# A change to a kernel

A Trainium2 kernel in raw Bass. Each change is traced through the code before it is run; then its result is given, and at the end why.

## The inputs

From the reference program:

~~~python
D_MODEL = 1024
BATCH = 1
SEQ = 512
DEPTH = 2
GRID_W = 64
CTX_LEN = 256
D_MIX = D_MODEL
GROUP_W = D_MIX // 4
HEAD_DIM = 64
NA_HEADS = GROUP_W // HEAD_DIM
NA_WIN_ROWS = 8
NA_WIN_COLS = 16
CONV_CH = GROUP_W
CONV_K = 31
GQA_Q_HEADS = GROUP_W // HEAD_DIM
GQA_KV_HEADS = GQA_Q_HEADS // 2
DIFF_HEADS = 4
DIFF_QK_DIM = GROUP_W // (2 * DIFF_HEADS)
DIFF_V_DIM = 2 * DIFF_QK_DIM
N_EXPERTS = 16
D_EXPERT = D_MODEL
EC_CAPACITY_FACTOR = 2
Q_BLOCK = 128
ROPE_BASE = 10000.0
EPS = 1e-6
IN_SPLITS = (
    NA_HEADS * HEAD_DIM, NA_HEADS * HEAD_DIM, NA_HEADS * HEAD_DIM,
    2 * CONV_CH,
    GQA_Q_HEADS * HEAD_DIM, GQA_KV_HEADS * HEAD_DIM, GQA_KV_HEADS * HEAD_DIM,
    2 * DIFF_HEADS * DIFF_QK_DIM, 2 * DIFF_HEADS * DIFF_QK_DIM, DIFF_HEADS * DIFF_V_DIM,
)
D_IN = sum(IN_SPLITS)
IN_OFFSETS = tuple(int(v) for v in np.cumsum(IN_SPLITS)[:-1])
kernel_name = "hybrid_parallel_group_diffusion_block"
~~~

The reference program's inputs, by name, type and shape:

~~~text
x: float32 [1, 512, 1024]
c: float32 [1, 1024]
ctx: float32 [1, 256, 1024]
c_ctx: float32 [1024]
norm1_g: float32 [2, 1024]
w_mod: float32 [2, 1024, 6144]
b_mod: float32 [2, 6144]
w_in: float32 [2, 1024, 2560]
na_rpb: float32 [2, 4, 15, 31]
conv_dw_w: float32 [2, 31, 256]
conv_dw_b: float32 [2, 256]
conv_ln_g: float32 [2, 256]
conv_ln_b: float32 [2, 256]
conv_pw_w: float32 [2, 256, 256]
conv_pw_b: float32 [2, 256]
gqa_qn_g: float32 [2, 64]
gqa_kn_g: float32 [2, 64]
diff_lq1: float32 [2, 32]
diff_lk1: float32 [2, 32]
diff_lq2: float32 [2, 32]
diff_lk2: float32 [2, 32]
diff_norm_g: float32 [2, 64]
w_out: float32 [2, 1024, 1024]
norm2_g: float32 [2, 1024]
w_router: float32 [2, 1024, 16]
w_gate: float32 [2, 16, 1024, 1024]
w_up: float32 [2, 16, 1024, 1024]
w_down: float32 [2, 16, 1024, 1024]
final_g: float32 [1024]
~~~

## The kernel

This version passes the check below. Parts that the changes do not touch are left out, as marked.

~~~python
from contextlib import ExitStack
import math
import numpy as np
import concourse.bass as bass
from concourse import mybir
F32 = mybir.dt.float32
I32 = mybir.dt.int32
U32 = mybir.dt.uint32
ALU = mybir.AluOpType
ACT = mybir.ActivationFunctionType
AX = mybir.AxisListType
P = 128
D = 1024
KD = D // P
LAT, CTX = 512, 256
TOK = LAT + CTX
TL, TC = LAT // P, CTX // P
LAYERS = 2
GRID_W, ROWS = 64, LAT // 64
WIN_R, WIN_C = 8, 16
TAPS = 31
HALO = TAPS // 2
HD = 64
DQ = 32
E = 16
CAP_L, CAP_C = 2 * LAT // E, 2 * CTX // E
EPS = 1e-6
RING = 4
BLK = 512
MOD_BLOCKS = 6 * D // BLK
IN_BLOCKS = 5
OUT_BLOCKS = D // BLK
PAIRS = E // 2
LAM_INIT = [0.8 - 0.6 * math.exp(-0.3 * l) for l in range(LAYERS)]
NEG = -1.0e30
SMALL = {}
# ... lines 37 to 42 left out
SMALL_N = _at
NA_COLS = ((0, 32), (0, 48), (16, 48), (32, 32))
NA_KEYS = [(ROWS * c0, ROWS * cn) for c0, cn in NA_COLS]
NA_TABLE = (0, 256, 256, 640)
MASK_N = 112
CONST = {}
# ... lines 49 to 53 left out
CONST_N = _at
QK_AT = 0
V_AT = QK_AT + 11 * TOK
WORK_AT = V_AT + 6 * 640
ZW = TOK + 4 * HALO
ACCW = ZW - 2 * HALO
TH_AT = WORK_AT
Z_AT = TH_AT + 2 * TOK
PW_AT = Z_AT + 2 * ZW
ACC_AT = PW_AT + 2 * 256
TAB_AT = ACC_AT + max(2 * ACCW, TOK + 2 * LAT)
TA_AT = TAB_AT + 4 * LAT
TB_AT = TA_AT + TOK
BIAS_DR = 14
N_EX, N_PT = 8, 2
PT_AT = WORK_AT
EX_AT = PT_AT + N_PT * 2 * TOK
MODT_AT = EX_AT + 4 * TOK
MODC_AT = EX_AT + N_EX * TOK
UTOK_AT = 0
XT_AT = 4 * D
XC_AT = XT_AT + D
IOTA_AT = XC_AT
SL_AT = IOTA_AT + LAT
AHEAD_AT = UTOK_AT + 6 * D
HE_AT = AHEAD_AT + 2 * KD * BLK
XE_AT = HE_AT + 3 * KD * 64
HTOK_AT = XE_AT + 2 * KD * 192
LG_AT = HTOK_AT
WRK_AT = LG_AT + 6 * E
VAL_AT = WRK_AT + LAT
RK_AT = VAL_AT + 64
RT_AT = RK_AT + 4 * P
YL_AT = HTOK_AT + 3 * 512
SLOT_AT = YL_AT + D
NINTH_AT = HE_AT
TK = 48
ARENA = max(MODC_AT + 512, TB_AT + TOK, SLOT_AT + 128)
assert HE_AT <= EX_AT and RT_AT + 256 <= YL_AT
def program(nc, a, out):
    ctx = ExitStack()
    with ctx:
        def sb(name, shape):
            return ctx.enter_context(nc.sbuf_tensor(name, shape, F32))
# ... lines 98 to 106 left out
        mod = sb("mod", [P, LAYERS, 48, 2])
# ... lines 108 to 111 left out
        sums = sb("sums", [P, 16])
        rsum = sb("rsum", [P, 16])
        rows_l = ctx.enter_context(nc.sbuf_tensor("rows_l", [P, PAIRS], I32))
        rows_c = ctx.enter_context(nc.sbuf_tensor("rows_c", [64, PAIRS], I32))
        add_l = ctx.enter_context(nc.sbuf_tensor("add_l", [64, E], I32))
        add_c = ctx.enter_context(nc.sbuf_tensor("add_c", [32, E], I32))
        ranks = ctx.enter_context(nc.sbuf_tensor("ranks", [TK, 64], U32))
        mx6 = sb("mx6", [P, 8])
        ps = ctx.enter_context(nc.psum_tensor("ps", [P, 8, 512], F32))
        y_rows = nc.dram_tensor("y_rows", [TOK, D], F32, kind="Internal").ap()
        u_rows = nc.dram_tensor("u_rows", [TOK, D], F32, kind="Internal").ap()
        def view(at, *shape, parts=P):
            n = int(np.prod(shape))
            v = arena[0:parts, at:at + n]
            if len(shape) == 2:
                v = v.rearrange("p (a b) -> p a b", b=shape[1])
            if len(shape) == 3:
                v = v.rearrange("p (a b c) -> p a b c", b=shape[1], c=shape[2])
            return v
        def sm(l, name):
            lo, hi = SMALL[name]
            return small[:, l, lo:hi]
        def cst(name, parts=P):
            lo, hi = CONST[name]
            return const[0:parts, lo:hi]
        psf = ps[:, :, :].rearrange("p b n -> p (b n)")
        def bank2(b, n=TOK):
            return psf[:, 512 * b:512 * b + n]
# ... lines 140 to 167 left out
        MOD_TOK = {"start": [view(EX_AT + 3 * TOK + i * 256, 256) for i in range(4)], "in": [view(TA_AT, 256), view(TB_AT, 256)],
# ... lines 169 to 172 left out
        HE_L = (HE_AT, NINTH_AT + KD * BLK)
# ... lines 174 to 177 left out
        filled = [ctx.enter_context(nc.semaphore(f"filled{s}")) for s in range(9)]
        used = [ctx.enter_context(nc.semaphore(f"used{s}")) for s in range(9)]
        names = ("loaded x_loaded stored cond_tanh cond_done mod_mm mod_cp mod_pk mod_ev self0 gain_done lam_dot lam_exp fin_mm fin_sq "
                 "fin_root fin_rinv fin_out y_zero iota_ld y_back e_addl e_addc").split()
        sig = {n: ctx.enter_context(nc.semaphore(n)) for n in names}
        SINCE = {}
        for names_, n_ in (("n1_sq n1_mm n2_sq o_mm o_ev", 8), ("n2_add", 6), ("n2_mm", 1), ("n1_pre n1_u n2_pre n2_u", 16), ("t_mm t_ev", 15),
# ... lines 185 to 188 left out
            for n in names_.split():
                SINCE[n] = n_
                sig[n, 0] = sig[n, 1] = ctx.enter_context(nc.semaphore(n))
        def since(n, l):
            return l * SINCE[n]
        per_layer = "tap e_clear u_st e_s e_g e_xmm e_xev e_gu e_tanh e_h e_dn e_y e_sc e_acc self".split()
        for n in ("e_ht", "e_hev", "e_cgu"):
            sig[n] = ctx.enter_context(nc.semaphore(n))
        at_sem = {n: ctx.enter_context(nc.semaphore("at_" + n))
                  for n in "s_mm s_max s_exp s_rec p_norm t_mm t_act t_dve o_mm o_ev self s_half".split()}
        for l in range(LAYERS):
            for n in per_layer:
                sig[n, l] = ctx.enter_context(nc.semaphore(f"{n}_{l}"))
        def parts_of(l, second=False):
            both = [(0, LAT, 0), (LAT, CTX, 1)]
            return both[:1] if (l and second) else both
        IN_ORDER = (1, 2, 0, 3, 4)
        MOD_C = MOD_BLOCKS
        STREAM = [("mod", m) for m in range(4)] + [("in", 0, 0)] + [("mod", m) for m in (4, 5)]
# ... lines 208 to 210 left out
        STREAMS = [STREAM, [("in", 1, b) for b in range(IN_BLOCKS)] + [("bias", 1)] + [("out", 1, b) for b in range(OUT_BLOCKS)]]
        EXP_SLOTS = ((2, 3, 6, 7, 1, 4, 5, 0) * 10 + (2, 3, 6, 1, 4, 5, 0) * 2 + (2, 3), (0, 4, 5, 2, 3, 1, 8, 6, 7))
        SLOTS = [[0, 1, 2, 3] * 3 + [0, 1, 2, 3, 0, 2, 3, 0, 2, 3, 1, 4, 5, 0, 2, 3, 1, 4, 5, 0], [0, 2, 3, 1, 0, 2, 3, 1]]
        at, n_at = {}, 0
# ... lines 215 to 221 left out
        FILLS = KD + KD // 2
        FILLS_AT = ((), (0, 1), (2, 3), (4, 5), (6, 7, 8), (9, 10, 11))
# ... lines 224 to 233 left out
        T_TILES = [("nq", 0, 0, 0), ("nq", 0, 1, 1), ("k", 0, 2, 2), ("k", 0, 3, 3),
# ... lines 235 to 237 left out
        V_COLS = [(1, 0, 256, 0), (3, 128, 128, 256), (4, 256, 256, 384)]
        def values(i):
            return [("v", i, t) for t in range(TL + TC)]
        v = values(0)
        P_STEPS = [("blk", 0), v[0], v[1], ("mod", 4), v[2], ("pick", 4), v[3], ("mod", 5), v[4], ("pick", 5), v[5],
# ... lines 243 to 251 left out
        MOD_N, MOD_R, MOD_G = range(13, 15), range(15, 21), range(21, 2 * MOD_BLOCKS)
        UT_FIRST = 4
        def place(kind, i):
            return max(n for n, x in enumerate([x for x in P_STEPS if x[0] == kind]) if x[1] == i)
        def t_width(l, kind):
            return TOK if (l == 0 or kind == "k") else LAT
        HN_BANK = (4, 4, 6)
        HN = [(4, "q"), (5, "q"), (6, "k")]
        ROPE = [(7, "swap16", 2), (8, "swap16", 2), (9, "swap16", 2), (10, "swap16", 2),
                (4, "swap32", 0), (5, "swap32", 0), (6, "swap32", 0)]
        A_PAIRS = (("G", 0), ("D", 0), ("D", 1), ("G", 1), ("N", 0), ("D", 2), ("D", 3), ("N", 1))
        QUAD_OUT = (4, 6, 5, 0, 7, 1)
        def sources(kind, g):
            if kind == "D":
                r = 64 * (g % 2)
                return 7 + g // 2, 9 + g // 2, ((r, 32), (r + 32, 32)), (384 + 64 * g,)
            if kind == "G":
                return 4 + g, 6, ((0, 64), (64, 64)), (256, 320)
            return g, 2 + g, ((0, 64), (64, 64)), (128 * g, 128 * g + 64)
        class Attention:
            pass
        def key_tiles(pair):
            kind, _, where, t = pair
            if where == "ctx":
                return [4, 5]
            if kind == "N":
                k0, kn = NA_KEYS[t]
                return [*range(k0 // P, (k0 + kn) // P), 4, 5]
            return list(range(6))
        def keys(pair):
            return P * len(key_tiles(pair))
        def quad_tiles(at_l, q):
            return key_tiles(at_l.pairs[at_l.heads[at_l.quads[q][0]][0]])
        A, totals = [], dict(pairs=0, units=0, recs=0, heads=0, fills=0, by_act=0, by_dve=0, quads=0, own=0, lat=0)
        for l in range(LAYERS):
            at_l = Attention()
            at_l.base = dict(totals)
            tiles = [("lat", t) for t in range(TL)] + [("ctx", t) for t in range(TC if l == 0 else 0)]
# ... lines 290 to 306 left out
            totals["recs"] += n
            totals["heads"] += len(at_l.heads)
            totals["fills"] += len(at_l.fills)
            totals["quads"] += len(at_l.quads)
            for owner, key in (("ACT", "by_act"), ("DVE", "by_dve")):
                totals[key] += sum(f[2] == owner for f in at_l.fills)
            A.append(at_l)
        def evacuated(at_l, f):
            return tuple(at_l.base[key] + sum(x[2] == owner for x in at_l.fills[:f + 1])
                         for owner, key in (("ACT", "by_act"), ("DVE", "by_dve")))
        def turned_last(at_l, h):
            q = h // 2
            return at_l.fills_of[q][0] + (len(quad_tiles(at_l, q)) * (1 + h % 2) - 1) // 4
        def unit_psum(where, i):
            return psf[:, TOK * i:TOK * i + TOK] if where == "lat" else psf[:, 512 * i:512 * i + CTX]
        def bias_table(l):
            return slots[slot_of[at["bias", l]]].rearrange("p k n -> p (k n)")[:, 0:4 * BIAS_DR * GRID_W]
        def pair_at(x):
            return 4.0 / 3.0 * x
        def fill_at(f):
            q, j, _ = f
            return pair_at(q) + 4.0 / 9.0 * j
        def mod_bank(m):
            return 2 + m if m < 4 else 6 + m % 2
        MOD_LATE = range(8, 13)
        MOD_FILL = range(8, 12)
        def late_bank(i):
            return 5 + i % 2 if MOD_LATE[i] in MOD_FILL else 2
        block = ctx.enter_context(nc.Block())
        @block.sync
        def _(sp):
            sp.dma_start(cond[:], a["cond"]).then_inc(sig["loaded"], 16)
            sp.dma_start(const[:], a["const"]).then_inc(sig["loaded"], 16)
            sp.dma_start(small[:], a["small"]).then_inc(sig["loaded"], 16)
            def fill(n, src):
                s = slot_of[n]
                if turn_of[n]:
                    sp.wait_ge(used[s], turn_of[n])
                dst = slots[s]
                if n == at["bias", 0] or n == at["bias", 1]:
                    dst = dst.rearrange("p k n -> p (k n)")[:, 0:4 * BIAS_DR * GRID_W]
                sp.dma_start(dst, src).then_inc(filled[s], 16)
            sp.dma_start(h[:], a["x"]).then_inc(sig["x_loaded"], 16)
            for l in range(LAYERS):
# ... lines 351 to 361 left out
                for j in range(12 * PAIRS):
# ... lines 363 to 369 left out
                    elif j < 9 and s == 6:
                        sp.wait_ge(sig["u_st", l], 16 * (TL + (TC if l == 0 else 0)))
                    elif j < 9 and s == 7:
                        sp.wait_ge(sig["ut_ev", l], since("ut_ev", l) + 2 * (TL + (TC if l == 0 else 0)))
                    fill(at["exp", l] + j, a["w_exp"][l, j // 12, j % 12])
            for k in range(KD):
# ... lines 376 to 379 left out
        def _(pe):
            def ready(n):
                pe.wait_ge(filled[slot_of[n]], 16 * (turn_of[n] + 1))
                return slots[slot_of[n]]
            def release(held):
                if held:
                    n, sem, count = held
                    pe.wait_ge(sem, count)
                    pe.sem_inc(used[slot_of[n]], 1)
            owed = []
            def pay():
                while owed:
                    release(owed.pop(0))
            def mod_products(m, bank):
                w = ready(at["mod", m])
                if m == MOD_LATE[-1]:
                    pe.wait_ge(sig["mod_ev"], m)
                elif m >= MOD_R[2]:
                    pe.wait_ge(sig["mod_cp"], m - 1)
                elif m >= 4:
                    pe.wait_ge(sig["mod_ev"], m - 1)
                for k in range(KD):
                    for c in range(2):
# ... lines 403 to 408 left out
                owed.append((at["mod", m], sig["mod_mm"], m + 1))
            def mod_pick(m, bank, tok, c0=256):
                pe.wait_ge(sig["mod_cp"], m + 1)
                for x in range(2):
                    mm = pe.matmul(ps[:, bank, c0 + 4 * x:c0 + 4 + 4 * x], tok[:, P * x:P * x + P], cst("pick"),
                                   start=True, stop=True)
                mm.then_inc(sig["mod_pk"], 1)
            def modulation(ms):
                for m in ms:
                    mod_products(m, mod_bank(m))
                    if m > ms[0]:
                        mod_pick(m - 1, mod_bank(m - 1), MOD_TOK["start"][(m - 1) % 4])
                pay()
                mod_pick(ms[-1], mod_bank(ms[-1]), MOD_TOK["start"][ms[-1] % 4])
            def norm_sum(which, l, parts, ks=range(KD)):
                for k in ks:
                    pe.wait_ge(sig[which + "_sq", l], since(which + "_sq", l) + k + 1)
                    for t0, n, c in parts:
                        mm = pe.matmul(ps[:, c, 0:n], cst("ones_d"), ex[:, k % 2, t0:t0 + n],
                                       start=k == 0, stop=k == KD - 1)
                    mm.then_inc(sig[which + "_mm", l], 1)
            def final_sum(k):
                pe.wait_ge(sig["fin_sq"], k + 1)
                pe.matmul(ps[:, 0, :], cst("ones_d"), ex[:, k % 2, 0:LAT], start=k == 0,
                          stop=k == KD - 1).then_inc(sig["fin_mm"], 1)
            pe.wait_ge(sig["loaded"], 48)
            for l in range(LAYERS):
# ... lines 436 to 444 left out
                for step in P_STEPS:
# ... lines 446 to 532 left out
                    elif what == "rope":
                        i = step[1]
                        tile, perm, _ = ROPE[i]
                        if i < 2:
                            pe.wait_ge(sig["t_ev", l], since("t_ev", l) + len(T_TILES))
                        else:
                            pe.wait_ge(sig["rp_done", l], since("rp_done", l) + i - 1)
# ... lines 540 to 542 left out
                                  stop=True).then_inc(sig["rp_mm", l], 1)
                pay()
                release(now)
                pe.wait_ge(sig["hn_root", l], since("hn_root", l) + 3)
                pe.wait_ge(sig["v_ev", l], since("v_ev", l) + nv)
                pe.wait_ge(sig["rp_add", l], since("rp_add", l) + 7)
                if l == 0:
                    pe.wait_ge(sig["mod_ev"], MOD_LATE[0])
                at_l, s, s0 = A[l], at_sem, A[l].base
                steps = [(p - 0.57, "scores", p) for p in range(len(at_l.pairs))]
                steps += [(fill_at(f) + 2.54, "turn", i) for i, f in enumerate(at_l.fills)]
                steps += [(pair_at(q) + 4.8, "values", q) for q in range(len(at_l.quads))]
                if l == 0:
                    steps += [(x - 0.45 - 0.07 * (x == 3), "mod", x) for x in range(4)] + [(34.8, "mod", 4)]
                    steps += [(x + 0.45 + 0.15 * (x == 3), "pick", x) for x in range(4)] + [(35.8, "pick", 4)]
                for _, what, i in sorted(steps):
                    if what == "scores":
                        kind, g, where, t = at_l.pairs[i]
                        qt, kt, rows, _ = sources(kind, g)
                        if i:
                            pe.wait_ge(s["s_max"], s0["units"] + 2 * i)
                        q0 = P * t if where == "lat" else LAT + P * t
                        if where == "lat" and kind == "N":
                            k0, kn = NA_KEYS[t]
                            cuts = [(0, LAT, TOK, LAT), (1, k0, k0 + kn, 2 * LAT), (0, k0, k0 + kn, 0), (1, LAT, TOK, TOK)]
                        elif where == "lat":
                            cuts = [(0, LAT, TOK, LAT), (1, CTX, TOK, 2 * LAT), (0, 0, LAT, 0), (1, 0, CTX, TOK)]
                        else:
                            cuts = [(0, LAT, TOK, 0), (1, LAT, TOK, 512)]
                        for n, (x, k0, k1, c0) in enumerate(cuts):
                            r0, rn = rows[x]
                            if n == 3:
                                pe.wait_ge(s["s_half"], s0["lat"] + i + 1)
                            mm = pe.matmul(psf[:, c0:c0 + k1 - k0], qk[r0:r0 + rn, qt, q0:q0 + P], qk[r0:r0 + rn, kt, k0:k1],
                                           start=True, stop=True, tile_position=(r0, 0))
                            if n == 0 and where == "lat":
                                mm.then_inc(s["s_half"], 1)
                        mm.then_inc(s["s_mm"], 1)
                    elif what == "turn":
                        q, j, _ = at_l.fills[i]
                        h0, (where, _), _ = at_l.quads[q]
                        if i >= 4:
                            owner = at_l.fills[i - 4][2]
                            done = evacuated(at_l, i - 4)
                            pe.wait_ge(s["t_act" if owner == "ACT" else "t_dve"], done[0 if owner == "ACT" else 1])
                        if l == 0 and i in (2, 3):
                            pe.wait_ge(sig["mod_ev"], MOD_FILL[i] + 1)
                        n = len(quad_tiles(at_l, q))
                        blocks_ = range(4 * j, min(4 * j + 4, 2 * n))
# ... lines 592 to 597 left out
                    elif what == "values":
# ... lines 599 to 605 left out
                        for x, kt in enumerate(ktiles):
                            for e in range(2):
# ... lines 608 to 610 left out
                                mm = pe.matmul(ps[64 * e:64 * e + 64, 7, 0:P], val[:, kt, v0:v0 + HD], pt[:, i % N_PT, c0:c0 + P],
                                               start=x == 0, stop=x == len(ktiles) - 1, tile_position=(0, 64 * e))
                        mm.then_inc(s["o_mm"], 1)
                    elif what == "mod":
                        mod_products(MOD_LATE[i], late_bank(i))
                    elif what == "pick":
                        pay()
                        mod_pick(MOD_LATE[i], late_bank(i), MOD_TOK["context"][i % 2])
                pay()
                pe.wait_ge(s["o_ev"], s0["quads"] + len(at_l.quads))
                wp = parts_of(0)[:2 - l]
                if l == 0:
                    pe.wait_ge(sig["mod_ev"], MOD_N[0])
                for i in range(2):
                    pe.wait_ge(sig["dn_sq", l], since("dn_sq", l) + i + 1)
                    for t0, n, c in wp:
                        mm = pe.matmul(ps[:, 2 * i + c, 0:n], cst("ones_h"), ex[:, i, t0:t0 + n], start=True, stop=True)
                    mm.then_inc(sig["dn_mm", l], 1)
                pe.wait_ge(sig["c_y", l], since("c_y", l) + 1)
                def out_products(i, ks):
                    for k in ks:
                        for t0, n, c in wp:
                            mm = pe.matmul(ps[:, 4 + 2 * (i % 2) + c, 0:n], w[:, k, P * (i % 4):P * (i % 4) + P],
                                           u[:, k, t0:t0 + n], start=k == 0, stop=k == KD - 1)
                    return mm
                for i in range(KD):
                    blk, ct = i // 4, i % 4
                    if ct == 0:
                        w = ready(at["out", l, blk])
                    if i == 0:
                        out_products(0, range(6))
                        out_products(1, range(6))
                        pe.wait_ge(sig["dn_done", l], since("dn_done", l) + 2)
                    if i >= 2:
                        pe.wait_ge(sig["o_ev", l], since("o_ev", l) + i - 1)
                    mm = out_products(i, range(6 if i < 2 else 0, KD))
                    mm.then_inc(sig["o_mm", l], 1)
                    pay()
                    if ct == 3:
                        owed.append((at["out", l, blk], sig["o_mm", l], since("o_mm", l) + i + 1))
                pay()
                pe.wait_ge(sig["n2_add", l], since("n2_add", l) + KD - 2)
                for t0, n, c in wp:
# ... lines 654 to 682 left out
                if l == 0:
                    pe.wait_ge(sig["mod_ev"], MOD_R[0])
                for x in range(2 * nt):
                    if x == UT_FIRST:
# ... lines 687 to 697 left out
                XW = 192 if both else P
# ... lines 699 to 711 left out
                if both:
# ... lines 713 to 717 left out
                    mod_pick(MOD_G[-1], 4, MOD_TOK["out"][MOD_G[-1] % 2], 8 * (MOD_G[-1] - MOD_G[0]))
                pe.wait_ge(sig["mod_cp"], 2 * MOD_BLOCKS)
                xe, he, h_tok = xe_of[l], he_of[l], h_tok_of[l]
                def gather(buf, cnt, groups=range(4)):
                    pe.wait_ge(sig["e_g", l], (cnt + 1) * (32 if both else 16))
                    for g0 in groups[::2]:
                        pe.wait_ge(sig["e_xev", l], cnt * 4 + g0)
                        for y in range(4):
                            d0, bank, c0 = P * (2 * g0 + y), 6 + y // 2, XW * (y % 2)
                            mm = pe.transpose(ps[:, bank, c0:c0 + P], xt[:, d0:d0 + P], cst("ident"))
                        for y in range(4 if both else 0):
                            d0, bank, c0 = P * (2 * g0 + y), 6 + y // 2, XW * (y % 2) + P
                            mm = pe.transpose(ps[:, bank, c0:c0 + 64], xc[0:64, d0:d0 + P], cst("ident", 64)[:, 0:64])
                        mm.then_inc(sig["e_xmm", l], 2)
                NI = 3 if both else 2
                DN = 3 * 2 if both else 2 * 2
# ... lines 734 to 756 left out
                def y_fill(n):
                    if n == 0:
                        pe.wait_ge(sig["y_back"], 16 * (TL + TC))
                        pe.wait_ge(sig["e_xev", l], 4 * PAIRS)
                    if n >= 2:
                        pe.wait_ge(sig["e_acc", l], n - 1)
                    for x in range(4):
                        dt, t = (n, x) if n < KD else (2 * (n - KD) + x // 2, TL + x % 2)
                        mm = pe.transpose(ps[:, 6 + n % 2, P * x:P * x + P], y_back[:, t, P * dt:P * dt + P], cst("ident"))
                    mm.then_inc(sig["e_sc", l], 1)
                gather(0, 0)
                pe.wait_ge(sig["r_slot", l], since("r_slot", l) + 1)
                pe.wait_ge(sig["mod_ev"], 2 * MOD_BLOCKS)
                for pp in range(PAIRS // 2):
                    for half_p in range(2):
# ... lines 772 to 776 left out
                        def tokens(k, i):
                            x0 = (0, 64, 128, 160)[i]
                            return xe[buf][:, k, x0:x0 + (64 if i < 2 else 32)]
                        def hidden(k, i):
                            return he[i][:, k, :] if i < 2 else he[2][:, k, 32 * (i - 2):32 * (i - 2) + 32]
                        def transpose_h(i):
                            pe.wait_ge(sig["e_h", l], pp * (2 * NI) + NI * half_p + i + 1)
                            for q in range(4):
                                mm = pe.transpose(ps[:, 2 * i, P * q:P * q + P], h_tok[i][:, P * q:P * q + P], cst("ident"))
                            mm.then_inc(sig["e_ht"], 1)
# ... lines 787 to 864 left out
        def _(act):
            act.wait_ge(sig["loaded"], 48)
            act.activation(cond_t[:], cond[:], ACT.Tanh, scale=0.5).then_inc(sig["cond_tanh"], 1)
            def mod_copy(m, bank, tok):
                act.wait_ge(sig["mod_mm"], m + 1)
                act.activation(tok, ps[:, bank, 0:256], ACT.Copy).then_inc(sig["mod_cp"], 1)
            def norm(which, l, parts):
                t1 = parts[-1][0] + parts[-1][1]
# ... lines 873 to 896 left out
                for t0, n, c in parts:
                    for k in range(KD):
                        act.wait_ge(sig[which + "_pre", l], since(which + "_pre", l) + KD * c + k + 1)
                        act.activation(u[:, k, t0:t0 + n], u[:, k, t0:t0 + n], ACT.Identity,
                                       bias=mod[:, l, sh + k, c:c + 1]).then_inc(sig[which + "_u", l], 1)
            for l in range(LAYERS):
                if l == 0:
# ... lines 904 to 978 left out
                for _, what, i in sorted(steps):
                    if what == "mod":
                        if i >= 2:
                            act.wait_ge(sig["mod_pk"], MOD_LATE[i] - 1)
                        mod_copy(MOD_LATE[i], late_bank(i), MOD_TOK["context"][i % 2])
                    elif what == "exp":
                        kn = keys(at_l.pairs[i // 2])
                        act.wait_ge(s["s_max"], s0["units"] + i + 1)
                        act.activation(ex[:, i % N_EX, 0:kn], ex[:, i % N_EX, 0:kn], ACT.Exp, scale=-1.0,
                                       bias=negmax[:, i % 16:i % 16 + 1],
# ... lines 989 to 997 left out
                    elif what == "out":
# ... lines 999 to 1001 left out
                        act.activation(u[:, dst, q0:q0 + P], ps[:, 7, 0:P], ACT.Copy).then_inc(s["o_ev"], 1)
                act.wait_ge(s["o_ev"], s0["quads"] + len(at_l.quads))
                wc = TOK if l == 0 else LAT
                for i in range(2):
# ... lines 1006 to 1014 left out
                for x in range(2 * nt):
                    if x == UT_FIRST:
# ... lines 1017 to 1020 left out
                        act.activation(wrk[0:E, :].rearrange("p (r c) -> p r c", c=GRID_W),
                                       psf[0:E, 0:LAT].rearrange("p (c r) -> p r c", r=ROWS), ACT.Copy, scale=0.5).then_inc(sig["r_afft", l], 1)
                    act.wait_ge(sig["ut_mm", l], since("ut_mm", l) + x + 1)
                    act.activation(utok[:, x // 2, 512 * (x % 2):512 * (x % 2) + 512], ps[:, 4 + x % 2, :],
# ... lines 1025 to 1033 left out
                XW = 192 if both else P
                xe, he, h_tok = xe_of[l], he_of[l], h_tok_of[l]
                def take_gather(buf, cnt, groups=range(4)):
                    for g in groups:
                        act.wait_ge(sig["e_xmm", l], cnt * 4 + g + 1)
                        act.activation(xe[buf][:, 2 * g:2 * g + 2, :],
                                       ps[:, 6 + g % 2, 0:2 * XW].rearrange("p (a b) -> p a b", b=XW),
                                       ACT.Copy).then_inc(sig["e_xev", l], 1)
                NI = 3 if both else 2
                DN = 3 * 2 if both else 2 * 2
# ... lines 1044 to 1049 left out
                        def tanh(i):
                            if i < 2:
                                act.wait_ge(sig["e_gu", l], pp * 16 + 8 * half_p + 5 + i)
                            else:
                                act.wait_ge(sig["e_cgu"], pp * 8 + 4 * half_p + 3)
                            act.activation(h_tok[i], ps[:, 2 * i, :], ACT.Tanh, scale=0.5).then_inc(sig["e_tanh", l], 1)
                        def h_transposed(i):
                            act.wait_ge(sig["e_ht"], pp * (2 * NI) + (l * 3 * PAIRS + NI * half_p + i + 1))
                            for c in range(2):
                                dst = he[i].rearrange("p (b c q) t -> p b c q t", b=2, c=2)[:, :, c, :, :]
                                src = ps[:, 2 * i, :].rearrange("p (b q c t) -> p b q c t", b=2, q=2, c=2)[:, :, :, c, :]
                                last = act.activation(dst, src, ACT.Copy)
                            last.then_inc(sig["e_hev"], 1)
# ... lines 1063 to 1118 left out
        def _(dve):
            selfs = {}
            def link(ins, key):
                selfs[key] = selfs.get(key, 0) + 1
                ins.then_inc(sig[key], 1)
                dve.wait_ge(sig[key], selfs[key])
# ... lines 1125 to 1142 left out
            def mod_copy(m, bank, tok):
                dve.wait_ge(sig["mod_mm"], m + 1)
                dve.tensor_copy(tok, ps[:, bank, 0:256]).then_inc(sig["mod_cp"], 1)
            def mod_add(m, bank, l, j, c0=256):
                dve.wait_ge(sig["mod_pk"], m + 1)
                dve.tensor_tensor(mod[:, l, bass.ds(j * 4, 4), :].rearrange("p (c x) d -> p x c d", x=2),
                                  ps[:, bank, c0:c0 + 8].rearrange("p (x c d) -> p x c d", x=2, c=2),
                                  bm[:, l, bass.ds(j * 4, 4), :].rearrange("p (c x) d -> p x c d", x=2),
                                  ALU.add).then_inc(sig["mod_ev"], 1)
            def modulation(ms):
                for m in ms:
                    if m >= 4:
                        mod_copy(m, mod_bank(m), MOD_TOK["start"][m % 4])
                    mod_add(m, mod_bank(m), m // MOD_BLOCKS, m % MOD_BLOCKS)
            def make_gain(l, i):
                g = sm(l, ("norm1", "norm2")[i]).rearrange("p (k c) -> p k c", c=2)
                dve.scalar_tensor_tensor(gain[:, i, :, :], mod[:, l, 24 * i + 8:24 * i + 16, :], 1.0, g, ALU.add,
                                         ALU.mult).then_inc(sig["gain_done"], 1)
                dve.wait_ge(sig["gain_done"], 2 * l + i + 1)
            def invert(l, part):
                t0, n, c = part
                link(dve.reciprocal(ex[:, 2, t0:t0 + n], ex[:, 2, t0:t0 + n]), ("self", l))
            def norm(which, l, parts, inverted=False):
                dve.wait_ge(sig[which + "_root", l], since(which + "_root", l) + 1)
                i = 0 if which == "n1" else 1
                for t0, n, c in parts:
                    if not inverted:
                        invert(l, (t0, n, c))
                    for k in range(KD):
                        dve.scalar_tensor_tensor(u[:, k, t0:t0 + n], h[:, k, t0:t0 + n], gain[:, i, k, c:c + 1],
                                                 ex[:, 2, t0:t0 + n], ALU.mult, ALU.mult).then_inc(sig[which + "_pre", l], 1)
            for l in range(LAYERS):
                me = ("self", l)
                if l == 0:
# ... lines 1177 to 1179 left out
                    modulation(range(4))
                    dve.wait_ge(sig["mod_ev"], 4)
                make_gain(l, 0)
                if l:
# ... lines 1184 to 1243 left out
                def head_norm(i):
                    tile, g = HN[i]
                    wd = t_width(l, g)
                    dve.wait_ge(sig["hn_root", l], since("hn_root", l) + i + 1)
                    link(dve.reciprocal(hn_tmp[i][:, 0:wd], hn_tmp[i][:, 0:wd]), me)
                    gcol = qn_s[:, 0:1] if g == "q" else sm(l, "kn")
                    dve.scalar_tensor_tensor(qk[:, tile, 0:wd], qk[:, tile, 0:wd], gcol, hn_tmp[i][:, 0:wd], ALU.mult,
                                             ALU.mult).then_inc(sig["hn_done", l], 1)
                def rotate(i):
                    tile, _, tb = ROPE[i]
                    dve.wait_ge(sig["rp_mm", l], since("rp_mm", l) + i + 1)
                    t = rope_tmp[i % 2]
                    dve.tensor_tensor(t, ps[:, 2 * (i % 2), :], tab[:, tb + 1, :], ALU.mult).then_inc(sig["rp_done", l], 1)
                    link(dve.tensor_tensor(qk[:, tile, 0:LAT], qk[:, tile, 0:LAT], tab[:, tb, :], ALU.mult), me)
                    dve.wait_ge(sig["rp_done", l], since("rp_done", l) + i + 1)
                    dve.tensor_tensor(qk[:, tile, 0:LAT], qk[:, tile, 0:LAT], t, ALU.add).then_inc(sig["rp_add", l], 1)
                    dve.wait_ge(sig["rp_add", l], since("rp_add", l) + i + 1)
# ... lines 1261 to 1271 left out
                bt = bias_table(l).rearrange("p (h n) -> p h n", h=4)
                last_biased = max(p for p, x in enumerate(at_l.pairs) if x[0] == "N" and x[2] == "lat")
                n_self = [s0["own"]]
                def own(ins):
                    n_self[0] += 1
                    ins.then_inc(s["self"], 1)
                    dve.wait_ge(s["self"], n_self[0])
                steps = [(u // 2 + 1.05 + 0.01 * (u % 2), "top", u) for u in range(2 * len(at_l.pairs))]
                for p, (kind, _, _, _) in enumerate(at_l.pairs):
                    steps += [(p + 2.31, "inverse", (p, 0))] if kind == "D" else [(p + 1.43 + 0.01 * i, "inverse", (p, i)) for i in range(2)]
                steps += [(fill_at(f) + 4.76, "turned", i) for i, f in enumerate(at_l.fills) if f[2] == "DVE"]
                if l == 0:
                    steps += [(x + 2.07, "pick", x) for x in range(4)] + [(36.1, "mod", 4), (37.1, "pick", 4)]
                for _, what, i in sorted(steps, key=lambda x: x[0]):
                    if what == "top":
                        p, x = i // 2, i % 2
                        kind, g, where, t = at_l.pairs[p]
                        dst, low = ex[:, i % N_EX, :], negmax[:, i % 16:i % 16 + 1]
                        src = unit_psum(where, x)
                        dve.wait_ge(s["s_mm"], s0["pairs"] + p + 1)
                        if i >= N_EX:
                            before = i - N_EX
                            if at_l.pairs[before // 2][0] == "D" and before % 2:
                                dve.wait_ge(s["s_rec"], s0["recs"] + at_l.rec_of[before // 2, 0])
                            else:
                                hd = at_l.heads.index((before // 2, before % 2))
                                dve.wait_ge(s["t_mm"], s0["fills"] + turned_last(at_l, hd) + 1)
                        if kind == "N" and where == "lat":
                            if p < 8:
                                dve.wait_ge(sig["bias_done", l], since("bias_done", l) + 1)
# ... lines 1302 to 1304 left out
                            dve.tensor_tensor_reduce(dst[:, 0:kn], src, bt[:, 2 * g + x, off:off + kn], -1.0, low,
                                                     ALU.add, ALU.min, low).then_inc(s["s_max"], 1)
                        else:
                            kn = TOK if where == "lat" else CTX
                            dve.tensor_scalar(dst[:, 0:kn], src, -1.0, 3.0e38, ALU.mult, ALU.min,
                                              accum_out=low).then_inc(s["s_max"], 1)
                        if i == 2 * last_biased + 1:
                            dve.wait_ge(s["s_max"], s0["units"] + i + 1)
                            dve.sem_inc(used[slot_of[at["bias", l]]], 1)
                    elif what == "inverse":
                        p, x = i
                        kind = at_l.pairs[p][0]
                        if kind == "D":
                            dve.wait_ge(s["s_exp"], s0["units"] + 2 * p + 2)
                            c = 2 * p % 16
                            own(dve.reciprocal(rsum[:, c:c + 2], sums[:, c:c + 2]))
# ... lines 1321 to 1325 left out
                        else:
                            c = (2 * p + x) % 16
                            dve.wait_ge(s["s_exp"], s0["units"] + 2 * p + x + 1)
                            dve.reciprocal(rsum[:, c:c + 1], sums[:, c:c + 1]).then_inc(s["s_rec"], 1)
                    elif what == "turned":
# ... lines 1331 to 1335 left out
                        dve.tensor_copy(pt[:, q % N_PT, 512 * j:512 * j + n], ps[:, 3 + i % 4, 0:n]).then_inc(s["t_dve"], 1)
                    elif what == "mod":
                        mod_copy(MOD_LATE[i], late_bank(i), MOD_TOK["context"][i % 2])
                    elif what == "pick":
                        mod_add(MOD_LATE[i], late_bank(i), MOD_LATE[i] // MOD_BLOCKS, MOD_LATE[i] % MOD_BLOCKS)
                wc = TOK if l == 0 else LAT
                for i in range(2):
                    dve.wait_ge(sig["dn_root", l], since("dn_root", l) + i + 1)
                    link(dve.reciprocal(ex[:, i, 0:wc], ex[:, i, 0:wc]), me)
                    dve.scalar_tensor_tensor(u[:, 6 + i, 0:wc], u[:, 6 + i, 0:wc], qn_s[:, 1:2], ex[:, i, 0:wc], ALU.mult,
                                             ALU.mult).then_inc(sig["dn_done", l], 1)
                for i in range(KD):
                    dve.wait_ge(sig["o_mm", l], since("o_mm", l) + i + 1)
                    for t0, n, c in parts_of(0)[:2 - l]:
                        last = dve.scalar_tensor_tensor(h[:, i, t0:t0 + n], ps[:, 4 + 2 * (i % 2) + c, 0:n],
                                                        mod[:, l, 16 + i, c:c + 1], h[:, i, t0:t0 + n], ALU.mult, ALU.add)
                    last.then_inc(sig["o_ev", l], 1)
                    if 0 < i < KD - 1:
                        wd = TOK if l == 0 else LAT
                        if i > 1:
                            dve.wait_ge(sig["n2_add", l], since("n2_add", l) + i - 1)
# ... lines 1357 to 1359 left out
                if l == 0:
                    dve.wait_ge(sig["mod_ev"], MOD_N[0])
                    make_gain(0, 1)
                norm("n2", l, parts_of(l, True))
# ... lines 1364 to 1432 left out
                if l == 0:
                    dve.wait_ge(sig["mod_pk"], 2 * MOD_BLOCKS)
                    for m in MOD_G:
                        mod_add(m, 4, 1, m - MOD_BLOCKS, 8 * (m - MOD_G[0]))
                    dve.wait_ge(sig["mod_ev"], 2 * MOD_BLOCKS)
                NI = 3 if both else 2
                h_tok = h_tok_of[l]
                for pp in range(PAIRS // 2):
                    for half_p in range(2):
# ... lines 1442 to 1463 left out
                        for dt in range(0 if both else KD):
                            dve.wait_ge(sig["e_sc", l], pp * 16 + 8 * half_p + dt + 1)
                            dve.scalar_tensor_tensor(h[:, dt, 0:LAT], ps[:, 6 + dt % 2, :], mod[:, l, 40 + dt, 0:1],
                                                     h[:, dt, 0:LAT], ALU.mult, ALU.add).then_inc(sig["e_acc", l], 1)
                def add_to(dt, c, src):
                    t0, n = ((0, LAT), (LAT, CTX))[c]
                    return dve.scalar_tensor_tensor(h[:, dt, t0:t0 + n], src, mod[:, l, 40 + dt, c:c + 1], h[:, dt, t0:t0 + n],
                                                    ALU.mult, ALU.add)
# ... lines 1472 to 1481 left out
                for dt in range(KD if both else 0):
                    dve.wait_ge(sig["e_sc", l], FILLS + dt + 1)
                    add_to(dt, 0, ps[:, 6 + dt % 2, :])
                    add_to(dt, 1, ps[:, 2 + 2 * (dt % 2), 0:CTX]).then_inc(sig["e_acc", l], 1)
                dve.wait_ge(sig["e_acc", l], FILLS + KD if both else 8 * PAIRS)
            dve.wait_ge(sig["fin_root"], 1)
# ... lines 1488 to 1493 left out
        def _(pool):
            for l in range(LAYERS):
# ... lines 1496 to 1517 left out
                nt = TL + (TC if l == 0 else 0)
                pool.wait_ge(sig["n2_pre", l], since("n2_pre", l) + KD * len(parts_of(l, True)))
                both = l == 0
                if both:
# ... lines 1522 to 1526 left out
                def take_rows(n):
                    p = n % PAIRS
                    if n:
                        pool.wait_ge(sig["e_xmm", l], 4 * n)
                    pool.indirect_dma_start(xt, None, u_rows[:, :], bass.IndirectOffsetOnAxis(rows_l[:, p:p + 1], 0)
                                            ).then_inc(sig["e_g", l], 16)
                    if both:
                        pool.indirect_dma_start(xc[0:64, :], None, u_rows[:, :], bass.IndirectOffsetOnAxis(rows_c[:, p:p + 1], 0)
                                                ).then_inc(sig["e_g", l], 16)
# ... lines 1536 to 1564 left out
def na_columns():
    j = [np.arange(16)[:, None] + 16 * t + np.zeros((1, NA_COLS[t][1]), int) for t in (0, 1, 3)]
    w = [np.zeros((16, 1), int) + NA_COLS[t][0] + np.arange(NA_COLS[t][1])[None, :] for t in (0, 1, 3)]
    return np.concatenate(j, 1), np.concatenate(w, 1)
def by_column():
    return np.arange(LAT).reshape(ROWS, GRID_W).T.reshape(-1)
def constants():
    c = np.zeros((P, CONST_N), np.float32)
    def put(name, v):
        lo, hi = CONST[name]
        c[:, lo:hi] = v
# ... lines 1576 to 1598 left out
def kernel(x, c, ctx, c_ctx, norm1_g, w_mod, b_mod, w_in, na_rpb, conv_dw_w, conv_dw_b, conv_ln_g, conv_ln_b,
# ... lines 1600 to 1603 left out
    L = LAYERS
    def cols(v):
        v = np.asarray(v)
        return np.moveaxis(v.reshape(*v.shape[:-1], -1, P), -1, -2)
    def blocks(w):
        w = np.asarray(w)
        n = w.shape[-1] // BLK
        w = w.reshape(*w.shape[:-2], KD, P, n, BLK)
        return np.ascontiguousarray(np.moveaxis(w, (-2, -3, -4), (-4, -3, -2)))
# ... lines 1613 to 1615 left out
    def put(name, v):
        lo, hi = SMALL[name]
        small[:, :, lo:hi] = np.moveaxis(np.asarray(v).reshape(L, P, -1), 0, 1)
    def twice(v):
        return np.repeat(cols(v)[..., None], 2, -1)
# ... lines 1621 to 1628 left out
    put("qn", np.tile(np.asarray(gqa_qn_g), (1, 2)))
    put("kn", np.tile(np.asarray(gqa_kn_g), (1, 2)))
    put("dn", np.tile(np.asarray(diff_norm_g), (1, 2)))
# ... lines 1632 to 1652 left out
    arrays = {
        "x": np.ascontiguousarray(np.moveaxis(stream.T.reshape(KD, P, TOK), 0, 1)),
        "cond": np.ascontiguousarray(np.stack([cols(np.asarray(c)[0]), cols(c_ctx)], -1)),
        "const": cmat, "tables": tables, "iota": np.tile(np.arange(LAT, dtype=np.float32), (P, 1)), "small": small, "rpb": rpb,
# ... lines 1657 to 1660 left out
    args = {n: nc.dram_tensor("in_" + n, v.shape, F32, kind="ExternalInput").ap() for n, v in arrays.items()}
    out = nc.dram_tensor("out_t", (P, KD, LAT), F32, kind="ExternalOutput").ap()
# ... lines 1663 to 1668 left out
~~~

## The check

Each version is built for the chip and then run in the instruction-level simulator with its race detector on. The run must end, and the outputs must be finite and agree with the reference within bounds. A version can fail by a data race, a semaphore race, a deadlock, NaN or inf, wrong values, a read of memory that it has not written, or a refusal by the build. The simulator fills memory that was never written with NaN and refuses most reads of bytes that still belong to an earlier tile.

## Change 1, to the kernel above

~~~diff
--- before.py
+++ after.py
@@ -317,8 +317,11 @@
         def turned_last(at_l, h):
             q = h // 2
             return at_l.fills_of[q][0] + (len(quad_tiles(at_l, q)) * (1 + h % 2) - 1) // 4
-        def unit_psum(where, i):
-            return psf[:, TOK * i:TOK * i + TOK] if where == "lat" else psf[:, 512 * i:512 * i + CTX]
+        FIRST_CTX = len(A_PAIRS) * TL
+        def unit_psum(where, p, x):
+            if where == "lat":
+                return psf[:, TOK * x:TOK * x + TOK]
+            return ps[:, p % 2, CTX * x:CTX * x + CTX]
         def bias_table(l):
             return slots[slot_of[at["bias", l]]].rearrange("p k n -> p (k n)")[:, 0:4 * BIAS_DR * GRID_W]
         def pair_at(x):
@@ -549,7 +552,7 @@
                 if l == 0:
                     pe.wait_ge(sig["mod_ev"], MOD_LATE[0])
                 at_l, s, s0 = A[l], at_sem, A[l].base
-                steps = [(p - 0.57, "scores", p) for p in range(len(at_l.pairs))]
+                steps = [(p - 0.57 - 0.5 * (p > FIRST_CTX), "scores", p) for p in range(len(at_l.pairs))]
                 steps += [(fill_at(f) + 2.54, "turn", i) for i, f in enumerate(at_l.fills)]
                 steps += [(pair_at(q) + 4.8, "values", q) for q in range(len(at_l.quads))]
                 if l == 0:
@@ -560,7 +563,7 @@
                         kind, g, where, t = at_l.pairs[i]
                         qt, kt, rows, _ = sources(kind, g)
                         if i:
-                            pe.wait_ge(s["s_max"], s0["units"] + 2 * i)
+                            pe.wait_ge(s["s_max"], s0["units"] + 2 * (i - (where == "ctx" and i > FIRST_CTX)))
                         q0 = P * t if where == "lat" else LAT + P * t
                         if where == "lat" and kind == "N":
                             k0, kn = NA_KEYS[t]
@@ -568,7 +571,7 @@
                         elif where == "lat":
                             cuts = [(0, LAT, TOK, LAT), (1, CTX, TOK, 2 * LAT), (0, 0, LAT, 0), (1, 0, CTX, TOK)]
                         else:
-                            cuts = [(0, LAT, TOK, 0), (1, LAT, TOK, 512)]
+                            cuts = [(0, LAT, TOK, 512 * (i % 2)), (1, LAT, TOK, 512 * (i % 2) + CTX)]
                         for n, (x, k0, k1, c0) in enumerate(cuts):
                             r0, rn = rows[x]
                             if n == 3:
@@ -1287,7 +1290,7 @@
                         p, x = i // 2, i % 2
                         kind, g, where, t = at_l.pairs[p]
                         dst, low = ex[:, i % N_EX, :], negmax[:, i % 16:i % 16 + 1]
-                        src = unit_psum(where, x)
+                        src = unit_psum(where, p, x)
                         dve.wait_ge(s["s_mm"], s0["pairs"] + p + 1)
                         if i >= N_EX:
                             before = i - N_EX
~~~

### Trace

1. The diff, hunk by hunk:
 - `FIRST_CTX = len(A_PAIRS) * TL` is new, with value 8 × 4 = 32. `unit_psum` now takes `(where, p, x)`. A latent unit keeps `psf[:, TOK * x:...]`. A context unit moves from bank x to bank `p % 2`, columns `CTX * x` to `CTX * x + CTX`.
 - The TensorE sort key of "scores" steps drops by 0.5 where `p > FIRST_CTX`.
 - The `s_max` wait before context scores with `i > FIRST_CTX` drops from `2 * i` to `2 * (i - 1)`.
 - The context `cuts` go to `512 * (i % 2)` and `512 * (i % 2) + CTX`, so both land in one bank.
 - The VectorE "top" step passes `p` and `x` to `unit_psum`.

2. New names and shapes. `FIRST_CTX` is defined before the blocks that use it. For p = 33, x = 1 the reader gets `ps[:, 1, 256:512]`, 256 fp32 wide. The writer's second cut has `c0 = 512 + 256 = 768`, and `psf[:, 768:1024]` is bank 1, columns 256 to 511. For p = 32 both sides name bank 0. Writer and reader agree on every parity, each matmul stays inside one bank, and VectorE still has a single PSUM input. The only printed call of `unit_psum` is the changed one.

3. Does `i > FIRST_CTX` pick the right pairs? `tiles` lists the four latent tiles and then, in layer 0 only, two context tiles. The loop forming the pairs is left out. If it runs tile by tile over the eight entries of `A_PAIRS`, pairs 0 to 31 are latent and 32 to 47 context. The wait also tests `where == "ctx"`, so a latent pair could not lose its full wait even under another order. Layer 1 has no context tiles, so it keeps the old waits and keys.

4. Is a bank overwritten while VectorE still reads it?
 - i = 32 waits for `s_max` at `s0["units"] + 64`, so all 64 latent units have been read before bank 0 is written.
 - i = 33 waits for 64 as well. Bank 1 then has only finished latent readers, and VectorE may be reading pair 32 in bank 0.
 - i = 34 waits for 66, so both units of pair 32 are read and bank 0 is free while pair 33 is in bank 1.
 - i = 47 waits for 92, so pair 45, the last user of bank 1, is read.
 The relaxed wait matches a two-bank rotation. `s_max` sits on the VectorE instructions themselves, so it counts completions.

5. Does the earlier key create a cycle? The key of scores 32 is 31.43, of scores 33 is 31.93, and of scores 34 is 32.93, so scores stay in pair order. Scores 34 needs the tops of pair 32, whose keys are 33.05 and 33.06. Those need `s_mm` for pair 32, issued earlier, and release of `ex` slots used four pairs before, at pair 28. Under the old code, scores i at i - 0.57 needed top i - 1, which needs the slots of pair i - 5: a gap of 4.43. Now scores i at i - 1.07 needs top i - 2 and pair i - 6: a gap of 4.93. The dependency is looser than before, so no cycle shows.

6. Do other bank users meet banks 0 and 1? Late modulation uses `late_bank(4)`: `MOD_LATE[4]` is 12, outside `MOD_FILL`, so bank 2. Turned fills are read from `3 + i % 4`, values go to bank 7. The `dn_mm` products into banks 0 to 3 follow the wait `s["o_ev"]` for all quads, hence after all scores are consumed. These close.

7. Now the two matmuls inside one context pair. The loop issues
 `pe.matmul(psf[:, c0:c0 + k1 - k0], qk[r0:r0 + rn, ...], ..., tile_position=(r0, 0))`
 with `r0, rn = rows[x]`. The first cut has x = 0, the second x = 1. By `sources`, kinds G and N have rows `((0, 64), (64, 64))`, and kind D has `((r, 32), (r + 32, 32))`. The two matmuls therefore run in different row tiles of the array.
 For i = 32, the first (kind G if the pair order holds) writes bank 0, columns 0 to 255, from row tile 0. The second writes bank 0, columns 256 to 511, from row tile 64. Both cover all 128 output partitions, hence every quadrant of bank 0. Before the change they went to banks 0 and 1.

8. Does anything order these two writes? The Trainium skill's PSUM page says that different row tiles may not access the same bank at the same time and that software must synchronize them; two such writes of one tiling mode into one bank × quadrant raise a collision, or give silently wrong sums when very narrow. Disjoint columns do not help, since the bank is one RAM. Its TensorE page says matmuls in distinct row groups run concurrently, starting about 4 ns apart, so a 256-column first matmul is still streaming when the second begins. Completion in program order does not keep the two from overlapping.
 The candidate guard is
 `if n == 3: pe.wait_ge(s["s_half"], s0["lat"] + i + 1)`
 with the matching increment `if n == 0 and where == "lat"`. Context `cuts` has only n = 0 and n = 1, so the wait is never reached, and the context branch never increments `s_half`. The only increment is `mm.then_inc(s["s_mm"], 1)` after both. Nothing lies between the two matmuls.

9. Why the latent case is different: there n = 0 writes bank 1 at column 512 from row tile x = 0, and n = 3 writes bank 1 at column 768 from row tile x = 1. That is the same pattern of two row tiles sharing a bank, and the `s_half` wait orders exactly that pair. The cuts between them, n = 1 in bank 2 and n = 2 in bank 0, share no bank with another row tile in flight. The changed context cuts have the latent hazard without its wait.

10. Could `start=True` on the second cut spoil the first's data instead? It clears bits of the bank and not data, and each cut is a complete one-matmul group, so no partial sum is lost. The fault is the unordered access itself. A neighbouring pair adds no second fault: pair i + 1 uses the other bank.

11. Weighing. The rotation, waits, sort keys and reader addresses agree, so no deadlock or stale read is expected. The first fault met is at the first context pair of layer 0 (i = 32), where two matmuls of different row tiles write the same bank with no semaphore between them, and it recurs at every context pair. The forecast is a data race in the form of a PSUM bank conflict, met before any output can be compared. The remaining doubt is whether the detector treats two row tiles of one queue as unordered; the kernel's own `s_half` guard points that way.

Verdict before the run: it fails with a data race (chance of passing: 6 in 100).

### Result

The version failed with a data race.

~~~text
PsumBankConflict: PSUM bank conflict (core 0): PE WRITE(ps) and the earlier PE WRITE(ps) both use PSUM bank 0, partitions 0-31, and nothing orders them: the earlier instruction is PE instruction #1242 and engine PE is only synchronized with PE instructions through #1233. PSUM collision: two Tensor Engine matmuls from different row tiles (stationary operands at SBUF partitions 0 and 64, tiling mode 64x128) write the same PSUM bank quadrant (partitions 0-127 and 0-127) without ordering. The PE array runs different row tiles of one tiling mode concurrently; on trn2 this is NRT error 1004 (PSUM_COLLISION) at 4 or more fp32 columns per matmul and silently wrong sums at 1-2 columns.
Prior Instruction I-2180 :  PE Matmult wait:S[at_s_max]>=64 out=[dt.float32@ps_set:[[4096, 128], [1, 256]]] in=[dt.float32@arena_set+5120:[[22016, 64], [1, 256]], dt.float32@arena_set+3584:[[22016, 64], [1, 128]]] start_tensor_calc=True stop_tensor_calc=True tile_size=(64, 128) tile_position=(0, 0) 
Current Instruction I-2181 :  PE Matmult out=[dt.float32@ps_set+256:[[4096, 128], [1, 256]]] in=[dt.float32@arena_set+1414144:[[22016, 64], [1, 256]], dt.float32@arena_set+1412608:[[22016, 64], [1, 128]]] start_tensor_calc=True stop_tensor_calc=True tile_size=(64, 128) tile_position=(64, 0)  update:S[at_s_mm]++1
~~~

## Trying a fix

Steps 7 and 8 found this: I-2180 and I-2181 are pair 32's two cuts, `tile_position` (0, 0) and (64, 0). The repair needs completion of cut 0 before the last cut. Counting `s_half` for every pair also needs base `s0["pairs"]`, else layer 1's waits could pass early.

~~~diff
--- before.py
+++ after.py
@@ -575,9 +575,9 @@
                         for n, (x, k0, k1, c0) in enumerate(cuts):
                             r0, rn = rows[x]
-                            if n == 3:
-                                pe.wait_ge(s["s_half"], s0["lat"] + i + 1)
+                            if n == len(cuts) - 1:
+                                pe.wait_ge(s["s_half"], s0["pairs"] + i + 1)
                             mm = pe.matmul(psf[:, c0:c0 + k1 - k0], qk[r0:r0 + rn, qt, q0:q0 + P], qk[r0:r0 + rn, kt, k0:k1],
                                            start=True, stop=True, tile_position=(r0, 0))
-                            if n == 0 and where == "lat":
+                            if n == 0:
                                 mm.then_inc(s["s_half"], 1)
                         mm.then_inc(s["s_mm"], 1)
~~~

Each pair now increments `s_half` once on cut 0, and its last cut waits for that count: `n == 3` for latent pairs, `n == 1` for context. The increment is already issued, so no cycle arises. The base must equal all earlier pairs, as `s_mm` already requires. Remaining risks are a left-out use of `s_half` and a hidden fault in the looser rotation of banks 0 and 1; both look unlikely. Chance of passing: 90 in 100.

The patched version passed the check.

The run confirms that ordering the cuts closes the conflict, and that `s_half` per pair with base `s0["pairs"]` fits both layers; the patched version was not run on a chip. That `s0["lat"]` would let layer 1 pass early rests on left-out lines and was not tested alone. The patch cures the fault and keeps the bank rotation. It gives up the overlap of a context pair's two matmuls. Putting the two cuts back in banks 0 and 1 with the old wait for `s_max` would mend the fault too, but it would take the rotation back.

## Why change 1 failed

The deciding rule, in the message and on the Trainium skill's PSUM page, is that different row tiles of one tiling mode may not write one bank quadrant at the same time, disjoint columns included. In the passing kernel the context cuts went to columns 0 and 512, banks 0 and 1, so they needed no wait. A chip would be harmed too: the same page gives `PSUM_COLLISION` (error 1004) at four or more fp32 columns.

The trace in hindsight. Steps 7 and 8 decided it, and they hold. Step 3 rested on the left-out loop that orders the pairs; the wait value, the row tiles and the operand offsets in the message bear its guess out for pair 32. The doubt in step 11, whether the detector treats two row tiles of one queue as unordered, is settled: it does. The failing run stopped at pair 32, before the rotation of step 4 was tried on later pairs; the patched version keeps that rotation with its waits and sort keys, and passed.

To carry over. When a change lets two matmuls of one tiling mode with different `tile_position` rows write the same quadrant of one PSUM bank, check that a semaphore wait or an explicit drain puts the completion of the first before the second, since disjoint columns and queue order do not keep row tiles apart.
